# Softmax jobs of the two self-attention branches: the transposition of the probability tile moved from the tensor engine to DMAs through DRAM plus a vector-engine block transpose

A Trainium2 kernel in Tile, reviewed for correctness before it was run.

## The reference

~~~python
import math
import jax, jax.numpy as jnp
from jax import lax
import numpy as np
D_MODEL = 2048
BATCH = 1
SEQ = 256
DEPTH = 1
HEAD_DIM = 64
BLOCK_Q = 128
SWA_HEADS = 16
SWA_KV_HEADS = 2
SWA_WINDOW = 128
NSA_HEADS = 16
NSA_KV_HEADS = 2
CMP_BLOCK = 32
CMP_STRIDE = 16
CMP_HIDDEN = 256
SEL_BLOCK = 64
SEL_TOPK = 16
SEL_LOCAL = 2
NSA_WINDOW = 512
REL_BUCKETS = 32
REL_MAX_DIST = 4096
REL_HEADS = SWA_HEADS + NSA_HEADS
MEM_LEN = 256
XA_HEADS = 4
XA_HEAD_DIM = 128
D_FF = 4 * D_MODEL
DN_ALPHA = (2.0 * DEPTH) ** 0.25
DN_BETA = (8.0 * DEPTH) ** -0.25
LN_EPS = 1e-5
NEG_INF = -1e30
FORCE_SCORE = 1e4
SPLIT_SIZES = (SWA_HEADS * HEAD_DIM, SWA_KV_HEADS * HEAD_DIM, SWA_KV_HEADS * HEAD_DIM, NSA_HEADS * HEAD_DIM,
               NSA_KV_HEADS * HEAD_DIM, NSA_KV_HEADS * HEAD_DIM, NSA_KV_HEADS * HEAD_DIM,
               NSA_KV_HEADS * HEAD_DIM, NSA_KV_HEADS * HEAD_DIM, NSA_KV_HEADS * HEAD_DIM,
               3 * NSA_HEADS, 2 * D_MODEL)
VALUE_COLS = (False, False, True, False, False, True, False, True, False, True, False, False)
kernel_name = "hybrid_swa_sink_nsa_gated_deepnorm"
def layer_norm(x, g, b):
    xf = x.astype(jnp.float32)
    mu = xf.mean(-1, keepdims=True)
    var = jnp.square(xf - mu).mean(-1, keepdims=True)
    y = (xf - mu) * lax.rsqrt(var + LN_EPS) * g.astype(jnp.float32) + b.astype(jnp.float32)
    return y.astype(x.dtype)
def rel_bucket(dist):
    exact = REL_BUCKETS // 2
    d = jnp.maximum(dist, 0)
    log_ratio = jnp.log(jnp.maximum(d, 1).astype(jnp.float32) / exact) / math.log(REL_MAX_DIST / exact)
    large = jnp.minimum(exact + (log_ratio * (REL_BUCKETS - exact)).astype(jnp.int32), REL_BUCKETS - 1)
    return jnp.where(d < exact, d, large)
def band_blocks(t, n_prev):
    B, S = t.shape[:2]
    nb = S // BLOCK_Q
    blk = t.reshape((B, nb, BLOCK_Q) + t.shape[2:])
    pad = jnp.zeros((B, n_prev) + blk.shape[2:], t.dtype)
    padded = jnp.concatenate([pad, blk], axis=1)
    return jnp.concatenate([padded[:, j:j + nb] for j in range(n_prev + 1)], axis=2)
def swa_sink_attention(q, k, v, sinks, rel_table):
    B, S = q.shape[:2]
    nb = S // BLOCK_Q
    G = SWA_KV_HEADS
    R = SWA_HEADS // G
    n_prev = -(-(SWA_WINDOW - 1) // BLOCK_Q)
    C = (n_prev + 1) * BLOCK_Q
    qb = q.reshape(B, nb, BLOCK_Q, G, R, HEAD_DIM) * (HEAD_DIM ** -0.5)
    kc = band_blocks(k, n_prev)
    vc = band_blocks(v, n_prev)
    logits = jnp.einsum('bnqgrd,bnkgd->bngrqk', qb, kc, preferred_element_type=jnp.float32)
    qi = jnp.arange(BLOCK_Q)
    kj = jnp.arange(C)
    dist = qi[:, None] + n_prev * BLOCK_Q - kj[None, :]
    bias = rel_table[rel_bucket(dist)].astype(jnp.float32).transpose(2, 0, 1).reshape(G, R, BLOCK_Q, C)
    kpos = jnp.arange(nb)[:, None, None] * BLOCK_Q - n_prev * BLOCK_Q + kj
    mask = (dist >= 0) & (dist < SWA_WINDOW) & (kpos >= 0)
    logits = jnp.where(mask[None, :, None, None], logits + bias, NEG_INF)
    sink = jnp.broadcast_to(sinks.astype(jnp.float32).reshape(1, 1, G, R, 1, 1), logits.shape[:-1] + (1,))
    probs = jax.nn.softmax(jnp.concatenate([logits, sink], axis=-1), axis=-1)[..., :-1]
    out = jnp.einsum('bngrqk,bnkgd->bnqgrd', probs.astype(v.dtype), vc)
    return out.reshape(B, S, SWA_HEADS * HEAD_DIM)
def compress_tokens(t, pos_emb, w1, w2):
    B, S, G = t.shape[:3]
    nc = (S - CMP_BLOCK) // CMP_STRIDE + 1
    idx = jnp.arange(nc)[:, None] * CMP_STRIDE + jnp.arange(CMP_BLOCK)[None, :]
    blocks = t[:, idx] + pos_emb[:, None, :]
    flat = blocks.transpose(0, 1, 3, 2, 4).reshape(B, nc, G, CMP_BLOCK * HEAD_DIM)
    return jax.nn.gelu(flat @ w1) @ w2
def nsa_attention(q, k_cmp, v_cmp, k_sel, v_sel, k_win, v_win, gate_logits,
                  cmp_pos_k, cmp_w1_k, cmp_w2_k, cmp_pos_v, cmp_w1_v, cmp_w2_v, rel_table):
    B, S = q.shape[:2]
    G = NSA_KV_HEADS
    R = NSA_HEADS // G
    qg = q.reshape(B, S, G, R, HEAD_DIM) * (HEAD_DIM ** -0.5)
    pos = jnp.arange(S)
    tbl = rel_table.reshape(REL_BUCKETS, G, R)
    kc = compress_tokens(k_cmp, cmp_pos_k, cmp_w1_k, cmp_w2_k)
    vc = compress_tokens(v_cmp, cmp_pos_v, cmp_w1_v, cmp_w2_v)
    nc = kc.shape[1]
    c_start = jnp.arange(nc) * CMP_STRIDE
    dist_c = pos[:, None] - (c_start + CMP_BLOCK - 1)[None, :]
    mask_c = dist_c >= 0
    bias_c = tbl[rel_bucket(dist_c)].astype(jnp.float32).transpose(2, 3, 0, 1)
    logits_c = jnp.einsum('bsgrd,bcgd->bgrsc', qg, kc, preferred_element_type=jnp.float32) + bias_c
    p_c = jax.nn.softmax(jnp.where(mask_c, logits_c, NEG_INF), axis=-1) * mask_c
    o_c = jnp.einsum('bgrsc,bcgd->bsgrd', p_c.astype(vc.dtype), vc)
    nsel = S // SEL_BLOCK
    s_start = jnp.arange(nsel) * SEL_BLOCK
    overlap = ((c_start[:, None] < s_start[None, :] + SEL_BLOCK) &
               (c_start[:, None] + CMP_BLOCK > s_start[None, :])).astype(jnp.float32)
    score = jnp.einsum('bgrsc,cj->bgsj', p_c, overlap)
    qblk = pos // SEL_BLOCK
    jsel = jnp.arange(nsel)
    causal = s_start[None, :] <= pos[:, None]
    back = qblk[:, None] - jsel[None, :]
    forced = (jsel[None, :] == 0) | ((back >= 0) & (back < SEL_LOCAL))
    score = jnp.where(causal, jnp.where(forced, FORCE_SCORE, score), -1.0)
    top = min(SEL_TOPK, nsel)
    top_val, top_idx = lax.top_k(score, top)
    top_ok = top_val >= 0
    nb = S // BLOCK_Q
    ks_blocks = k_sel.reshape(B, nsel, SEL_BLOCK, G, HEAD_DIM).transpose(0, 3, 1, 2, 4)
    vs_blocks = v_sel.reshape(B, nsel, SEL_BLOCK, G, HEAD_DIM).transpose(0, 3, 1, 2, 4)
    n_prev = -(-(NSA_WINDOW - 1) // BLOCK_Q)
    P = n_prev * BLOCK_Q
    kw_pad = jnp.pad(k_win, ((0, 0), (P, 0), (0, 0), (0, 0)))
    vw_pad = jnp.pad(v_win, ((0, 0), (P, 0), (0, 0), (0, 0)))
    b_ix = jnp.arange(B)[:, None, None, None]
    g_ix = jnp.arange(G)[None, :, None, None]
    def block_fn(args):
        i, q_i, idx_i, ok_i = args
        qpos = i * BLOCK_Q + jnp.arange(BLOCK_Q)
        kg = ks_blocks[b_ix, g_ix, idx_i]
        vg = vs_blocks[b_ix, g_ix, idx_i]
        kpos = idx_i[..., None] * SEL_BLOCK + jnp.arange(SEL_BLOCK)
        dist = qpos[:, None, None] - kpos
        mask = ok_i[..., None] & (dist >= 0)
        bias = tbl[rel_bucket(dist), g_ix[..., None]].astype(jnp.float32)
        logits = jnp.einsum('bqgrd,bgqnkd->bgrqnk', q_i, kg, preferred_element_type=jnp.float32)
        logits = jnp.where(mask[:, :, None], logits + bias.transpose(0, 1, 5, 2, 3, 4), NEG_INF)
        shp = logits.shape
        p = jax.nn.softmax(logits.reshape(shp[:4] + (-1,)), axis=-1).reshape(shp)
        o_s = jnp.einsum('bgrqnk,bgqnkd->bqgrd', p.astype(vg.dtype), vg)
        kw = lax.dynamic_slice_in_dim(kw_pad, i * BLOCK_Q, P + BLOCK_Q, axis=1)
        vw = lax.dynamic_slice_in_dim(vw_pad, i * BLOCK_Q, P + BLOCK_Q, axis=1)
        kpos_w = i * BLOCK_Q - P + jnp.arange(P + BLOCK_Q)
        dist_w = qpos[:, None] - kpos_w[None, :]
        mask_w = (dist_w >= 0) & (dist_w < NSA_WINDOW) & (kpos_w[None, :] >= 0)
        bias_w = tbl[rel_bucket(dist_w)].astype(jnp.float32).transpose(2, 3, 0, 1)
        logits_w = jnp.einsum('bqgrd,bkgd->bgrqk', q_i, kw, preferred_element_type=jnp.float32) + bias_w
        p_w = jax.nn.softmax(jnp.where(mask_w, logits_w, NEG_INF), axis=-1)
        o_w = jnp.einsum('bgrqk,bkgd->bqgrd', p_w.astype(vw.dtype), vw)
        return o_s, o_w
    q_blocks = qg.reshape(B, nb, BLOCK_Q, G, R, HEAD_DIM).transpose(1, 0, 2, 3, 4, 5)
    idx_blocks = top_idx.reshape(B, G, nb, BLOCK_Q, top).transpose(2, 0, 1, 3, 4)
    ok_blocks = top_ok.reshape(B, G, nb, BLOCK_Q, top).transpose(2, 0, 1, 3, 4)
    o_s, o_w = lax.map(block_fn, (jnp.arange(nb), q_blocks, idx_blocks, ok_blocks))
    o_s = o_s.transpose(1, 0, 2, 3, 4, 5).reshape(B, S, G, R, HEAD_DIM)
    o_w = o_w.transpose(1, 0, 2, 3, 4, 5).reshape(B, S, G, R, HEAD_DIM)
    g = jax.nn.sigmoid(gate_logits).reshape(B, S, G, R, 3)
    out = g[..., 0:1] * o_c + g[..., 1:2] * o_s + g[..., 2:3] * o_w
    return out.reshape(B, S, NSA_HEADS * HEAD_DIM)
def hybrid_mixer(x, w_in, attn_sinks, rel_table, cmp_pos_k, cmp_w1_k, cmp_w2_k, cmp_pos_v, cmp_w1_v, cmp_w2_v,
                 w_branch_swa, w_branch_nsa, w_mix_out):
    B, S, _ = x.shape
    h = x @ w_in
    offsets = np.cumsum(SPLIT_SIZES)[:-1].tolist()
    (q_a, k_a, v_a, q_b, k_c, v_c, k_s, v_s, k_w, v_w, g_nsa, g_merge) = jnp.split(h, offsets, axis=-1)
    kv = lambda t, n: t.reshape(B, S, n, HEAD_DIM)
    y_a = swa_sink_attention(kv(q_a, SWA_HEADS), kv(k_a, SWA_KV_HEADS), kv(v_a, SWA_KV_HEADS),
                             attn_sinks, rel_table[:, :SWA_HEADS])
    y_b = nsa_attention(kv(q_b, NSA_HEADS), kv(k_c, NSA_KV_HEADS), kv(v_c, NSA_KV_HEADS),
                        kv(k_s, NSA_KV_HEADS), kv(v_s, NSA_KV_HEADS), kv(k_w, NSA_KV_HEADS), kv(v_w, NSA_KV_HEADS),
                        g_nsa, cmp_pos_k, cmp_w1_k, cmp_w2_k, cmp_pos_v, cmp_w1_v, cmp_w2_v,
                        rel_table[:, SWA_HEADS:])
    g_a, g_b = jnp.split(g_merge, 2, axis=-1)
    merged = jax.nn.sigmoid(g_a) * (y_a @ w_branch_swa) + jax.nn.sigmoid(g_b) * (y_b @ w_branch_nsa)
    return merged @ w_mix_out
def memory_cross_attention(x, mem, w_q, w_kv, w_o):
    B, S, _ = x.shape
    M = mem.shape[1]
    q = (x @ w_q).reshape(B, S, XA_HEADS, XA_HEAD_DIM) * (XA_HEAD_DIM ** -0.5)
    k, v = jnp.split(mem @ w_kv, 2, axis=-1)
    k = k.reshape(B, M, XA_HEADS, XA_HEAD_DIM)
    v = v.reshape(B, M, XA_HEADS, XA_HEAD_DIM)
    p = jax.nn.softmax(jnp.einsum('bshd,bmhd->bhsm', q, k, preferred_element_type=jnp.float32), axis=-1)
    o = jnp.einsum('bhsm,bmhd->bshd', p.astype(v.dtype), v).reshape(B, S, XA_HEADS * XA_HEAD_DIM)
    return o @ w_o
def squared_relu_mlp(x, w1, w2):
    return jnp.square(jax.nn.relu(x @ w1)) @ w2
def setup_inputs(seed: int = 0) -> dict:
    key = jax.random.key(seed)
    keys = iter(jax.random.split(key, 64))
    f32 = jnp.float32
    L = DEPTH
    def normal(shape, std):
        return jax.random.normal(next(keys), shape, f32) * std
    x = normal((BATCH, SEQ, D_MODEL), 1.0)
    mem = normal((BATCH, MEM_LEN, D_MODEL), 1.0)
    w_in = jnp.concatenate([normal((L, D_MODEL, n), D_MODEL ** -0.5 * (DN_BETA if is_v else 1.0))
                            for n, is_v in zip(SPLIT_SIZES, VALUE_COLS)], axis=-1)
    attn_sinks = normal((L, SWA_HEADS), 0.5)
    rel_bias_table = normal((REL_BUCKETS, REL_HEADS), 0.5)
    cmp_pos_k = normal((L, CMP_BLOCK, HEAD_DIM), 0.1)
    cmp_w1_k = normal((L, CMP_BLOCK * HEAD_DIM, CMP_HIDDEN), (CMP_BLOCK * HEAD_DIM) ** -0.5)
    cmp_w2_k = normal((L, CMP_HIDDEN, HEAD_DIM), CMP_HIDDEN ** -0.5)
    cmp_pos_v = normal((L, CMP_BLOCK, HEAD_DIM), 0.1)
    cmp_w1_v = normal((L, CMP_BLOCK * HEAD_DIM, CMP_HIDDEN), (CMP_BLOCK * HEAD_DIM) ** -0.5)
    cmp_w2_v = normal((L, CMP_HIDDEN, HEAD_DIM), CMP_HIDDEN ** -0.5)
    w_branch_swa = normal((L, SWA_HEADS * HEAD_DIM, D_MODEL), DN_BETA * (SWA_HEADS * HEAD_DIM) ** -0.5)
    w_branch_nsa = normal((L, NSA_HEADS * HEAD_DIM, D_MODEL), DN_BETA * (NSA_HEADS * HEAD_DIM) ** -0.5)
    w_mix_out = normal((L, D_MODEL, D_MODEL), DN_BETA * D_MODEL ** -0.5)
    ln1_g = 1.0 + normal((L, D_MODEL), 0.02)
    ln1_b = normal((L, D_MODEL), 0.02)
    xa_w_q = normal((L, D_MODEL, XA_HEADS * XA_HEAD_DIM), D_MODEL ** -0.5)
    xa_w_kv = jnp.concatenate([normal((L, D_MODEL, XA_HEADS * XA_HEAD_DIM), D_MODEL ** -0.5),
                               normal((L, D_MODEL, XA_HEADS * XA_HEAD_DIM), DN_BETA * D_MODEL ** -0.5)], axis=-1)
    xa_w_o = normal((L, XA_HEADS * XA_HEAD_DIM, D_MODEL), DN_BETA * (XA_HEADS * XA_HEAD_DIM) ** -0.5)
    ln2_g = 1.0 + normal((L, D_MODEL), 0.02)
    ln2_b = normal((L, D_MODEL), 0.02)
    mlp_w1 = normal((L, D_MODEL, D_FF), DN_BETA * D_MODEL ** -0.5)
    mlp_w2 = normal((L, D_FF, D_MODEL), DN_BETA * D_FF ** -0.5)
    ln3_g = 1.0 + normal((L, D_MODEL), 0.02)
    ln3_b = normal((L, D_MODEL), 0.02)
    return {"x": x, "mem": mem, "w_in": w_in, "attn_sinks": attn_sinks, "rel_bias_table": rel_bias_table,
            "cmp_pos_k": cmp_pos_k, "cmp_w1_k": cmp_w1_k, "cmp_w2_k": cmp_w2_k,
            "cmp_pos_v": cmp_pos_v, "cmp_w1_v": cmp_w1_v, "cmp_w2_v": cmp_w2_v,
            "w_branch_swa": w_branch_swa, "w_branch_nsa": w_branch_nsa, "w_mix_out": w_mix_out,
            "ln1_g": ln1_g, "ln1_b": ln1_b, "xa_w_q": xa_w_q, "xa_w_kv": xa_w_kv, "xa_w_o": xa_w_o,
            "ln2_g": ln2_g, "ln2_b": ln2_b, "mlp_w1": mlp_w1, "mlp_w2": mlp_w2,
            "ln3_g": ln3_g, "ln3_b": ln3_b}
def reference(x, mem, w_in, attn_sinks, rel_bias_table, cmp_pos_k, cmp_w1_k, cmp_w2_k, cmp_pos_v, cmp_w1_v,
              cmp_w2_v, w_branch_swa, w_branch_nsa, w_mix_out, ln1_g, ln1_b, xa_w_q, xa_w_kv, xa_w_o,
              ln2_g, ln2_b, mlp_w1, mlp_w2, ln3_g, ln3_b):
    h = x
    for l in range(DEPTH):
        mix = hybrid_mixer(h, w_in[l], attn_sinks[l], rel_bias_table, cmp_pos_k[l], cmp_w1_k[l], cmp_w2_k[l],
                           cmp_pos_v[l], cmp_w1_v[l], cmp_w2_v[l], w_branch_swa[l], w_branch_nsa[l], w_mix_out[l])
        h = layer_norm(DN_ALPHA * h + mix, ln1_g[l], ln1_b[l])
        xa = memory_cross_attention(h, mem, xa_w_q[l], xa_w_kv[l], xa_w_o[l])
        h = layer_norm(DN_ALPHA * h + xa, ln2_g[l], ln2_b[l])
        ff = squared_relu_mlp(h, mlp_w1[l], mlp_w2[l])
        h = layer_norm(DN_ALPHA * h + ff, ln3_g[l], ln3_b[l])
    return h
_drawn_inputs = setup_inputs
def setup_inputs(seed=0):
    import zlib
    import numpy as np
    out = dict(_drawn_inputs(seed))
    spreads = {}
    factors = {'attn_sinks': 39.261,
     'rel_bias_table': 5.092,
     'cmp_pos_k': 8.0,
     'cmp_w1_k': 8.0,
     'cmp_w2_k': 8.0,
     'cmp_pos_v': 8.0,
     'cmp_w1_v': 3.629,
     'cmp_w2_v': 3.193,
     'ln1_g': 2.709,
     'ln1_b': 2.882,
     'ln2_g': 7.899,
     'ln2_b': 7.478,
     'ln3_g': 8.401,
     'ln3_b': 8.21}
    for name, (base, spread) in spreads.items():
        noise = np.random.default_rng([zlib.crc32(name.encode()), seed]).standard_normal(out[name].shape)
        drawn = base * np.exp(spread * noise) if base else spread * noise
        out[name] = __import__('jax').numpy.asarray(drawn.astype(out[name].dtype))
    for name, factor in factors.items():
        out[name] = (out[name] * factor).astype(out[name].dtype)
    return out
~~~

## The kernel before

This version passed the check below.

Parts that the change does not touch are left out, as marked.

~~~python
import math
from contextlib import ExitStack
import numpy as np
import concourse.bass as bass
import concourse.tile as tile
from concourse import mybir
from concourse._compat import with_exitstack
from concourse.masks import make_identity
F32 = mybir.dt.float32
F32R = mybir.dt.float32r
AF = mybir.ActivationFunctionType
OP = mybir.AluOpType
AX = mybir.AxisListType.X
PSUM = bass.MemoryType.PSUM
P = 128
S = 256
D = 2048
KD = D // P
NEG = -1e30
EPS = 1e-5
ALPHA = 2.0 ** 0.25
GELU_C = math.sqrt(2.0 / math.pi)
COL_QA, COL_KA, COL_VA, COL_QB = 0, 1024, 1152, 1280
COL_KC, COL_KS = 2304, 2560
COL_GA, COL_GB = 3120, 5168
RAW_BUFS = 5
AHEAD = 3
CMP_AT = 7
CHUNK = 1072
SPLIT = 1152
# ... lines 31 to 47 left out
class Side:
# ... lines 49 to 54 left out
    def phase(self, which):
        if which == "pe":
            self.slots += 1
        if which == "pe" and self.jobs and (self.slots % 2 or self.jobs[0][1] not in ("swa", "nsa")):
            gen, label = self.jobs.pop(0)
            self.add(gen, label)
# ... lines 61 to 67 left out
    def require(self, *labels):
        while any(i[1] in labels for i in self.active) or any(j[1] in labels for j in self.jobs):
            self.phase("ev")
            self.phase("pe")
    def take(self, name):
        while name in self.locks:
            yield "pe"
        self.locks.add(name)
    def give(self, name):
        self.locks.remove(name)
@with_exitstack
def layer(ctx: ExitStack, tc: tile.TileContext, x, mem, w_in, attn_sinks, rel_bias_table,
# ... lines 80 to 87 left out
    const = ctx.enter_context(tc.tile_pool(name="const", bufs=1))
    stream = ctx.enter_context(tc.tile_pool(name="stream", bufs=1))
    big = ctx.enter_context(tc.tile_pool(name="big", bufs=1))
    psum = ctx.enter_context(tc.tile_pool(name="psum", bufs=1, space=PSUM))
    def slot(i, shape, dt, name):
        return big.tile(shape, dt, tag=f"T{i}", name=name)
    def bank(tag, name, shape=(P, 512), bufs=None):
        return psum.tile(list(shape), F32, tag=tag, name=name, bufs=bufs or (4 if tag == "acc" else 1))
    idle = const.tile([P, 2], F32R, name="idle")
# ... lines 97 to 103 left out
    ident = const.tile([P, P], F32, name="ident")
    make_identity(nc, ident)
    ones = const.tile([P, 2], F32, name="ones")
    rowmask, mhalf = ones[:, 0:1], ones[:, 1:2]
    nc.vector.memset(rowmask, 1.0)
    nc.vector.memset(rowmask[0:31], 0.0)
    sinks = const.tile([P, 16], F32, name="sinks")
    nc.vector.memset(mhalf, -0.5)
    stats = const.tile([P, 9, 6], F32, name="stats")
    mv = const.tile([P, 2, 2], F32, name="mv")
    rstd = const.tile([P, 2, 2], F32, name="rstd")
# ... lines 115 to 120 left out
    def emit_load():
        c = state["load"]
        raw = stream.tile([P, CHUNK], F32, tag="raw", name="raw", bufs=RAW_BUFS)
        for j, (dst, src) in enumerate(chunks[c].loads):
            (nc.scalar if c == 0 and 0 < j < 3 else nc.sync).dma_start(out=dst(raw), in_=src)
        raws[c] = raw
        state["load"] += 1
# ... lines 128 to 130 left out
    def split_tile(t):
        first = state["split"] == 0
        if first and t == "h":
            stream.tile([P, 120], F32, tag="pad0", name="pad0")
        new = stream.tile([P, SPLIT], F32R, tag=t, name=t, bufs=AHEAD + 1)
        if first:
            stream.tile([P, 64 if t == "h" else 320], F32, tag="pad" + t, name="pad" + t)
# ... lines 138 to 155 left out
    def run_chunks():
        for i, ch in enumerate(chunks):
            if ch.pre:
                ch.pre()
# ... lines 160 to 165 left out
            if ch.post:
                ch.post()
                emit_splits(ahead)
                emit_loads()
            side.phase("pe")
    def row_src(w, k, n0, n):
        return w[k * P:(k + 1) * P, n0:n0 + n]
    def mm_x(acc, xh, xl, h, l, cols, first, last, ends=None):
# ... lines 174 to 180 left out
        for s in range(2):
            for lhs, rhs in ((xh, h), (xh, l), (xl, h)):
                for b, (c0, c1) in enumerate(cols):
                    nc.tensor.matmul(acc[s, b], lhsT=lhs(s), rhs=rhs[:, c0:c1], start=False,
                                     stop=lhs is xl and (s, b) == ends)
    def mm_w(acc, xh, xl, h, l, first, last, opens=None, closes=None, cols=None):
        for t, a in enumerate(acc):
            c0 = cols[t] if cols else t * P
            c = slice(c0, c0 + P)
# ... lines 190 to 194 left out
    def block_x(w, kt, n0, n, lhs, evac, tags=("acc",) * 4, pre=None, pres=None, with_split=None, rows_last=0, extra=(),
# ... lines 196 to 201 left out
        for k0 in range(0, kt, a_k):
            def mm(h, l, k0=k0):
# ... lines 204 to 206 left out
                if rows_last and k0 >= kt - rows_last:
# ... lines 208 to 212 left out
                    if k0 == kt - 1:
                        if halves and rows_last < kt:
                            evac.add(1, nb - 1, box["acc"][1, nb - 1])
                        for s in range(2):
                            for b in range(nb):
                                if halves and (s, b) == (1, nb - 1):
                                    for i, tag in enumerate(halves):
                                        a = bank(tag, "acc")[:, :bw // 2]
                                        mm_rows(held, s, b, a, i * bw // 2)
# ... lines 222 to 278 left out
    def copy_any(out_, in_, scale=None):
        flip["n"] ^= 1
        if flip["n"]:
            if scale is None:
                nc.scalar.copy(out_, in_)
            else:
                nc.scalar.mul(out_, in_, scale)
        else:
            if scale is None:
                nc.vector.tensor_copy(out_, in_)
            else:
                nc.vector.tensor_scalar(out_, in_, scale, None, op0=OP.mult)
    def hilo(h_ap, l_ap, src, scale=None):
        if scale is None:
            nc.scalar.copy(h_ap, src)
            nc.vector.tensor_sub(l_ap, src, fp(h_ap))
        else:
            nc.scalar.mul(h_ap, src, scale)
            nc.vector.scalar_tensor_tensor(l_ap, src, scale, fp(h_ap), op0=OP.mult, op1=OP.subtract)
    def transpose_pairs(src, parts, pairs, tag):
        for m in pairs:
            if tag == "mi":
                yield from side.take(tag)
            ps = bank(tag, "tr")
            for k in range(2):
                for s in range(2):
                    c = (2 * m + k) * P
                    nc.tensor.transpose(ps[:, (2 * k + s) * P:(2 * k + s + 1) * P], src[:, s, c:c + P], ident)
            yield "ev"
            hilo(parts.part(0, 2 * m, 2 * m + 2), parts.part(1, 2 * m, 2 * m + 2), ps.rearrange("p (k s) -> p k s", k=2))
            if tag == "mi":
                side.give(tag)
            yield "pe"
    pa_cm = tc.tile_pool(name="pa", bufs=1, reuse_waits="tile")
    pa = pa_cm.__enter__()
    xraw = slot(5, [P, 2, D], F32, "xraw")
    def parts_tile(i, name):
        return slot(i, [P, KD // 2, 2, S], F32R, name)
    xk = Parts(parts_tile(0, "xt0"), parts_tile(1, "xt1"))
    def x_cols(c0, c1):
        return xraw[:, :, c0:c1], x[:, c0:c1].rearrange("(s p) n -> p s n", p=P)
    nc.sync.dma_start(out=x_cols(0, P)[0], in_=x_cols(0, P)[1])
    early = slot(3, [P, 4096], F32, "early")
    kraw = early[:, :768].rearrange("p (i s) -> p i s", i=3)
    oneh, umsk, usb = (early[:32, 768 + 384 * i:1152 + 384 * i] for i in range(3))
    posd = [early[:32, 1920 + P * i:2048 + P * i] for i in range(2)]
    w2k = early[:, 2944:3200].rearrange("p (k n) -> p k n", k=2)
    hr = early[:, 3200:3712].rearrange("p (k g h c) -> p k g h c", k=2, g=2, h=4)
    w2v = early[:, 3712:3840].rearrange("p (k n) -> p k n", k=2)
    ht = early[:, 3840:3904].rearrange("p (t c) -> p t c", t=2)
    post = early[:, 3904:3968].rearrange("p (i c) -> p i c", i=2)
    tab = early[:32, 3968:4000]
    sel = early[:, 4000:4032]
    nc.gpsimd.memset(hr, 0.0)
    udram = tc.dram_tile([32, 384], F32, name="udram")
    memd = tc.dram_tile([P, KD, 8, 32], F32, name="memd")
    tbias = {}
    def load_bias(u):
        t = pa.tile([P, 4, S], F32, tag="tbias", name="tbias", bufs=2)
        ud = udram
        nc.gpsimd.dma_start(out=t, in_=bass.AP(tensor=ud.tensor, offset=ud.offset + 4 * u * 384,
                                               ap=[[1, P], [384, 4], [1, S]]))
        tbias[u] = t
    def small_start():
        for _ in range(8):
            yield "pe"
        yield from side.take("mi")
        ps = bank("mi", "ups")
        nc.tensor.matmul(ps[:32, :384], lhsT=tab, rhs=oneh, start=True, stop=True)
        for i in range(2):
            nc.tensor.transpose(ps[:, 384 + 32 * i:416 + 32 * i], posd[i], ident[:32, :32])
        yield "ev"
        nc.vector.tensor_add(usb, ps[:32, :384], umsk)
        nc.vector.tensor_copy(post, ps[:, 384:448].rearrange("p (i j) -> p i j", i=2))
        side.give("mi")
        nc.gpsimd.dma_start(out=udram, in_=usb)
        yield "pe"
        yield "ev"
        load_bias(0)
        load_bias(1)
    vs = pa.tile([P, 2, 3, 2, P], F32R, name="vs")
    kah = pa.tile([P, 2, S], F32R, name="kah")
    kal = pa.tile([P, 2, S], F32R, name="kal")
    ksh = pa.tile([P, 2, 512], F32R, name="ksh")
    ksl = pa.tile([P, 2, 512], F32R, name="ksl")
    blk = slot(2, [P, 2, KD, 32], F32, "blk")
    bst = slot(4, [P, KD, P], F32R, "bst")
    for i in range(4):
        nc.gpsimd.tensor_copy(sel[32 * i:32 * i + 32], ident[32 * i:32 * i + 32, 32 * i:32 * i + 32])
    nc.gpsimd.memset(blk, 0.0)
    hid = {}
    vcs = pa.tile([P, 2, P], F32R, name="vcs")
    bdh = pa.tile([P, 4, P], F32R, name="bdh")
    bdl = pa.tile([P, 4, P], F32R, name="bdl")
    gt = pa.tile([P, 2, 48], F32, name="gt")
    kc = pa.tile([P, 2, 2, 16], F32R, name="kc")
    nc.gpsimd.memset(fp(bdh), 0.0)
    nc.gpsimd.memset(fp(bdl), 0.0)
    small = {5: [(tab, rel_bias_table), (oneh, onehot), (umsk, umask)],
             6: [(t, pos[0].unsqueeze(1).to_broadcast([32, 2, 64])) for t, pos in zip(posd, (cmp_pos_k, cmp_pos_v))]
             + [(sinks, attn_sinks[0:1, :].to_broadcast([P, 16]))],
             7: [(w2k[:, :, j * 64:(j + 1) * 64], cmp_w2_k[0].rearrange("(k p) d -> p k d", p=P)) for j in range(2)]
             + [(w2v, cmp_w2_v[0].rearrange("(k p) d -> p k d", p=P))]}
    def kv_loads(k):
        rows = w_in[k * P:(k + 1) * P]
        own = [(lambda r: r[:, 128:944], rows[:, COL_KC:COL_KC + 816]),
               (lambda r: r[:, 0:128], rows[:, COL_KA:COL_KA + 128]),
               (lambda r: r[:, 944:1072], rows[:, COL_VA:COL_VA + 128])]
        pieces = {1: (1,), 2: (2,), 3: (3,), 4: (4,), 6: (5,), 8: (6,), 10: (7,)}.get(k, ())
        more = [x_cols(S * m, S * m + S) for m in pieces] + small.get(k, []) if k else [x_cols(P, S)]
        more = [(lambda r, t=t: t, src) for t, src in more]
        return own + more
    KEYS = (464, 496)
# ... lines 392 to 405 left out
    def stacks():
        for i, (kh, kl, c0) in enumerate(((kah, kal, 0), (ksh, ksl, 0), (ksh, ksl, S))):
            for g in range(2):
                src = kraw[64 * g:64 * g + 64, i, :]
# ... lines 410 to 419 left out
    def compress_blocks():
        cps = cbox["c"]
        for i in range(2):
            v = cps[:, i * S:(i + 1) * S].rearrange("p (c j t) -> p t j c", j=8, t=2)
            pv = post[:, i, :].rearrange("p (j t) -> p t j", t=2)
            for g in range(2):
# ... lines 426 to 432 left out
                yield "ev"
            hilo(bst[:, :, 64 * i:64 * i + 32], bst[:, :, 64 * i + 32:64 * i + 64], blk[:, i])
            yield "ev"
    def evac_c(acc):
        for t in range(2):
            for b, c0, n in ((0, 0, 2), (2, 304, 1)):
                v = acc[f"x{t}"][:, c0:c0 + n * P].rearrange("p (b g d) -> p b g d", b=n, g=2)
                hilo(vs[:, t, b:b + n, :, 0:64], vs[:, t, b:b + n, :, 64:128], v)
            nc.scalar.activation(gt[:, t], acc[f"x{t}"][:, 256:304], AF.Tanh, scale=0.5)
        nc.scalar.copy(kraw[:, 2, :], acc["w1"][:, :S])
# ... lines 443 to 451 left out
    def x_tile(k):
        ps = bank("pt", "xtr")
        for s in range(2):
            nc.tensor.transpose(ps[:, s * P:(s + 1) * P], xraw[:, s, k * P:(k + 1) * P], ident)
        hilo(xk.part(0, k, k + 1), xk.part(1, k, k + 1), ps[:, :S].unsqueeze(1))
    def make_c():
        for k in range(KD):
# ... lines 459 to 499 left out
    def compress():
# ... lines 501 to 503 left out
        nc.vector.tensor_copy(hs_[:, S:], hid["ps"][:, S:])
        yield "pe"
        yield from side.take("mi")
        ps = [bank("mi", "hidt"), bank("pt", "hidt")]
        for i in range(2):
            r = slice(64 * i, 64 * i + 64)
# ... lines 510 to 519 left out
        nc.vector.tensor_mul(hq, hq, hx)
        yield "pe"
        yield "ev0"
        nc.scalar.activation(hq, hq, AF.Tanh, scale=GELU_C)
# ... lines 524 to 528 left out
        for _ in range(3):
            yield "pe"
        yield from side.take("mi")
        ps = bank("mi", "kvc")
# ... lines 533 to 536 left out
                nc.tensor.matmul(ps[:, 64 + 64 * g:128 + 64 * g],
                                 lhsT=hr[:, t, g].rearrange("p h c -> p (h c)"), rhs=w2v[:, t, :],
                                 start=t == 0, stop=t == 1)
        yield "ev"
        side.give("mi")
        hilo(kc[:, :, 0, :], kc[:, :, 1, :], two(ps[:, :32]), 0.0625)
        hilo(vcs[:, :, 0:64], vcs[:, :, 64:128], two(ps[:, 64:192]), 0.5)
    qraw = {}
    def evac_q(i, j, tiles):
        if j == 0:
            qraw[i] = slot(5 - i, [P, 8, S], F32, f"qraw{i}")
        for b, t in enumerate(tiles):
            copy_any(qraw[i][:, 4 * j + 2 * b:4 * j + 2 * b + 2, :], two(t))
        return qraw[i]
    def stack_q(qs, raw):
        for b in range(4):
            for e in range(2):
                if qs is qs_b:
                    yield "ev1"
                elif e == 0:
                    yield "ev"
                src = raw[64 * e:64 * e + 64, 2 * b:2 * b + 2, :]
                h_ap = qs[64 * e:64 * e + 64, 4 * b + e:4 * b + e + 3:2, :]
                l_ap = qs[64 * (1 - e):64 * (1 - e) + 64, 4 * b + e:4 * b + e + 3:2, :]
                nc.scalar.copy(h_ap, src)
                nc.vector.tensor_sub(l_ap, src, fp(h_ap))
    qs_a = qs_b = None
    yt = {}
    class Unit:
        pass
    def unit(u):
        n = Unit()
        n.u, n.nsa, n.g, n.h0 = u, u >= 4, (u % 4) // 2, 4 * (u % 4)
        n.qs = qs_b if n.nsa else qs_a
        n.o = {}
        return n
    def o_bank(n, s):
        n.o[s] = bank(("mi", "o")[s], "o")
        return n.o[s]
    def softmax_job(n, s, qk, regions, order, pv, gate=None, sink=None, first=False, stop=False, done=False, last=False):
        yield "pe"
        lg = bank("lg", "lg")
        for c, w, h, rh, rl in qk:
            o = lg[:, c:c + w]
            if len(rh.shape) == 3:
                o = two(o)
            q = n.qs[:, n.h0 + h, s * P:(s + 1) * P]
            nc.tensor.matmul(o, lhsT=q, rhs=rh, start=True, stop=False)
            nc.tensor.matmul(o, lhsT=q, rhs=rl, start=False, stop=True)
        yield "ev"
        nr = len(regions)
        st = pa.tile([P, 4, 4], F32, tag="st", name="st", bufs=5)
        mx, nm, sm, es = (st[:, i, :nr] for i in range(4))
        p = pa.tile([P, 512], F32, tag="p", name="p", bufs=4)
        for i, (c, w, h) in enumerate(regions):
            nc.vector.tensor_tensor_reduce(p[:, c:c + w], lg[:, c:c + w], tbias[n.u][:, h, :w][:, ::-1], 1.0, -3e38,
                                           OP.add, OP.max, mx[:, i:i + 1])
        if last and n.u + 2 < 8:
            load_bias(n.u + 2)
        if sink:
            sk = sinks[:, n.h0 + sink[0]:n.h0 + sink[1]]
            nc.vector.tensor_max(mx, mx, sk)
        nc.vector.tensor_scalar(nm, mx, -1.0, None, op0=OP.mult)
        if sink:
            nc.vector.tensor_add(es, sk, nm)
        yield "ev0"
        for i, (c, w, h) in enumerate(regions):
            nc.scalar.activation(p[:, c:c + w], p[:, c:c + w], AF.Exp, bias=nm[:, i:i + 1], accum_out=sm[:, i:i + 1])
        if sink:
            nc.scalar.activation(es, es, AF.Exp)
        yield "ev0"
        if sink:
            nc.vector.tensor_add(sm, sm, es)
        nc.vector.reciprocal(sm, sm)
        if gate is not None:
            smv = two(sm) if len(gate.shape) == 3 else sm
            nc.vector.tensor_mul(smv, smv, gate)
        pr = p.rearrange("p (r w) -> p r w", r=nr)
        nc.gpsimd.tensor_mul(pr, pr, sm.unsqueeze(2).to_broadcast([P, nr, 512 // nr]))
        yield "pe"
        pt = bank("pt", "pt")
        for i, b in enumerate(order):
            nc.tensor.transpose(pt[:, i * P:(i + 1) * P], p[:, b * P:(b + 1) * P], ident)
        yield "ev"
        pth = pa.tile([P, 512], F32R, tag="pth", name="pth", bufs=2)
        ptl = pa.tile([P, 512], F32R, tag="ptl", name="ptl", bufs=2)
        hilo(pth, ptl, pt)
        yield "pe"
        o = o_bank(n, s) if first else n.o[s]
        for i, (c, w, v, oc) in enumerate(pv):
            nc.tensor.matmul(o[:, oc:oc + w], lhsT=v, rhs=pth[:, c:c + w], start=first and i == 0, stop=False)
            nc.tensor.matmul(o[:, oc:oc + w], lhsT=v, rhs=ptl[:, c:c + w], start=False, stop=stop and i == len(pv) - 1)
        if done:
            yield "ev"
            name = "b" if n.nsa else "a"
            if name not in yt:
                t = slot(2 if n.nsa else 5, [P, 2, 8, S], F32R, "yt")
                yt[name] = (t[:, 0], t[:, 1])
            yl = pa.tile([64, 512], F32, tag="yl", name="yl", bufs=1)
            y = pa.tile([P, 2, P], F32, tag="y", name="y", bufs=1)
            nc.scalar.copy(yl, o[64:128, :])
            yield "ev1"
            for e in range(2):
                a, b = (t.rearrange("p (k e q) -> p e k q", k=2, e=2)[:, e] for t in (o[0:64, :], yl))
                nc.vector.tensor_add(y[64 * e:64 * e + 64], a, b)
            yield "ev1"
            k0 = 2 * (n.u % 4)
            th, tl = yt[name]
            hilo(th[:, k0:k0 + 2, s * P:(s + 1) * P], tl[:, k0:k0 + 2, s * P:(s + 1) * P], y)
    def swa_unit(u):
        n = unit(u)
        g = n.g
        for hp in range(2):
            hh = (2 * hp, 2 * hp + 1)
            side.job(softmax_job(
                n, 1, [(i * S, S, h, kah[:, g, :], kal[:, g, :]) for i, h in enumerate(hh)],
                [(i * S, S, h) for i, h in enumerate(hh)], (0, 2, 1, 3),
                [(t * S, S, vs[:, t, 2, g, :], hp * S) for t in range(2)],
                sink=(2 * hp, 2 * hp + 2), first=hp == 0, stop=hp == 1, done=hp == 1), "swa")
        side.job(softmax_job(
            n, 0, [(h * P, P, h, kah[:, g, :P], kal[:, g, :P]) for h in range(4)],
            [(h * P, P, h) for h in range(4)], range(4), [(0, 512, vs[:, 0, 2, g, :], 0)],
            sink=(0, 4), first=True, stop=True, done=True, last=True), "swa")
    def cmp_job(n):
        yield "pe"
        g = n.g
        lg = bank("lg", "lgc")
        for s in range(2):
            for h in range(4):
                nc.tensor.matmul(lg[:, (4 * s + h) * 32:(4 * s + h + 1) * 32], lhsT=n.qs[:, n.h0 + h, s * P:(s + 1) * P],
                                 rhs=kc[:, g].rearrange("p a c -> p (a c)"), start=True, stop=True)
        yield "ev"
        p = pa.tile([P, 2, 4, 32], F32, tag="pc", name="pc", bufs=1)
        nc.gpsimd.memset(p, NEG)
        lv = lg[:, :S].rearrange("p (s h a c) -> p a s h c", s=2, h=4, a=2)
        t = tbias[n.u]
        for s, w in ((0, 7), (1, 15)):
            d = p[:, s, :, 0:w]
            nc.vector.tensor_add(d, lv[:, 1, s, :, 0:w], t[:, :, 0:16 * w:16][:, :, ::-1])
            nc.vector.tensor_add(d, lv[:, 0, s, :, 0:w], d)
        pv = p.rearrange("p s h c -> p (s h) c")
        cm = pa.tile([P, 3, 8], F32, tag="cm", name="cm", bufs=1)
        nc.vector.reduce_max(cm[:, 0], pv, axis=AX)
        nc.vector.tensor_sub(pv, pv, cm[:, 0].unsqueeze(2).to_broadcast([P, 8, 32]))
        yield "ev0"
        pf = p.rearrange("p s h c -> p (s h c)")
        nc.scalar.activation(pf, pf, AF.Exp)
        yield "ev0"
        nc.vector.reduce_sum(cm[:, 1], pv, axis=AX)
        nc.vector.reciprocal(cm[:, 1], cm[:, 1])
        nc.vector.tensor_mul(cm[:, 1].rearrange("p (s h) -> p s h", s=2), cm[:, 1].rearrange("p (s h) -> p s h", s=2),
                             gt.rearrange("p s (h j) -> p j s h", j=3)[:, 0, :, n.h0:n.h0 + 4])
        nc.vector.tensor_mul(cm[:, 1, 0:4], cm[:, 1, 0:4], rowmask.to_broadcast([P, 4]))
        nc.gpsimd.tensor_mul(pv, pv, cm[:, 1].unsqueeze(2).to_broadcast([P, 8, 32]))
        yield "pe"
        pt = bank("pt", "ptc")
        for s in range(2):
            nc.tensor.transpose(pt[:, s * P:(s + 1) * P], pf[:, P * s:P * s + P], ident)
        yield "ev"
        ptt = pa.tile([P, 512], F32, tag="p", name="ptt", bufs=4)
        nc.scalar.copy(ptt[:, :S], pt[:, :S])
        for s in (1, 0):
            yield "evb"
            for h in range(4):
                r = slice(32 * h, 32 * h + 32)
                hilo(bdh[r, h, :], bdl[r, h, :], ptt[r, s * P:(s + 1) * P])
            yield "pe"
            o = o_bank(n, s)
            for part in (bdh, bdl):
                nc.tensor.matmul(o, lhsT=vcs[:, g, :], rhs=part.rearrange("p h q -> p (h q)"), start=part is bdh,
                                 stop=False)
    def nsa_unit(u):
        n = unit(u)
        g = n.g
        side.job(cmp_job(n), "nsa")
        for b in range(2):
            for hp in range(2):
                hh = (2 * hp, 2 * hp + 1)
                cols = slice(b * S, b * S + S)
                side.job(softmax_job(
                    n, 1, [(i * S, S, h, ksh[:, g, cols], ksl[:, g, cols]) for i, h in enumerate(hh)],
                    [(i * S, S, h) for i, h in enumerate(hh)], (0, 2, 1, 3),
                    [(t * S, S, vs[:, t, b, g, :], hp * S) for t in range(2)],
                    gate=gt[:, 1].rearrange("p (h j) -> p j h", j=3)[:, 1 + b, n.h0 + 2 * hp:n.h0 + 2 * hp + 2],
                    stop=b == 1 and hp == 1, done=b == 1 and hp == 1), "nsa")
        def rk(t):
            return two(t[:, g, :])[:, :, :P]
        for hp in range(2):
            hh = (2 * hp, 2 * hp + 1)
            side.job(softmax_job(
                n, 0, [(i * S, S, h, rk(ksh), rk(ksl)) for i, h in enumerate(hh)],
                [((2 * i + b) * P, P, h) for i, h in enumerate(hh) for b in range(2)], (0, 2, 1, 3),
                [(b * S, S, vs[:, 0, b, g, :], hp * S) for b in range(2)],
                gate=gt[:, 0].rearrange("p (h j) -> p h j", j=3)[:, n.h0 + 2 * hp:n.h0 + 2 * hp + 2, 1:3],
                stop=hp == 1, done=hp == 1, last=hp == 1), "nsa")
    def evac_qa(tiles):
        raw = evac_q(0, 1, tiles)
        def begin():
            nonlocal qs_a
            qs_a = slot(2, [P, 16, S], F32R, "qs_a")
            yield from stack_q(qs_a, raw)
            yield "pe"
            yield "pe"
            for u in range(4):
                swa_unit(u)
        side.add(begin(), "swa")
    def evac_qb(tiles):
        raw = evac_q(1, 1, tiles)
        def begin():
            nonlocal qs_b
            qs_b = slot(3, [P, 16, S], F32R, "qs_b")
            yield from stack_q(qs_b, raw)
            yield "ev"
# ... lines 750 to 754 left out
    evac_first.add(len(chunks) - 1)
    block_w(w_in, COL_QA, 512, xk, lambda tiles: evac_q(0, 0, tiles), tags=("lg", "pt"))
    block_w(w_in, COL_QA + 512, 512, xk, evac_qa)
    for i, ch in enumerate(make_cmp()):
        chunks.insert(KD + CMP_AT + 1 + 2 * i, ch)
    block_w(w_in, COL_QB, 512, xk, lambda tiles: evac_q(1, 0, tiles), pre=lambda: side.require("stacks"))
# ... lines 761 to 766 left out
    def pairs_of(n0, tiles):
        return [(slice(n0 // P + 2 * b, n0 // P + 2 * b + 2), two(t)) for b, t in enumerate(tiles)]
    def evac_ga(n0):
        def evac(tiles):
# ... lines 771 to 780 left out
    def load_rows(dst, src):
        for c in range(0, D, 512):
            yield "ev"
            nc.sync.dma_start(out=dst[:, :, c:c + 512], in_=src[:, c:c + 512].rearrange("(s p) n -> p s n", p=P))
    def place_blocks():
        for k in range(KD):
            for a in range(4):
                yield "ev"
                c = k * P + 32 * a
                nc.sync.dma_start(out=memd[32 * a:32 * a + 32, k], in_=mem[:, c:c + 32].rearrange("(b j) i -> j b i", j=32))
    def load_blocks():
        for k in range(0, KD, 4):
            yield "ev"
            nc.sync.dma_start(out=box["memraw"][:, k:k + 4].rearrange("p k (b i) -> p k b i", i=32), in_=memd[:, k:k + 4])
    def swap_pools():
        side.require("swa", "nsa", "stacks")
        pa_cm.__exit__(None, None, None)
        box["pbcm"] = tc.tile_pool(name="pb", bufs=1, reuse_waits="tile")
        pb = box["pb"] = box["pbcm"].__enter__()
        side.require("blocks")
        box["memraw"] = pb.tile([P, KD, S], F32, tag="memraw", name="memraw")
# ... lines 802 to 809 left out
    def evac_bb(n0):
        def evac(tiles):
# ... lines 812 to 818 left out
            def g():
                yield "ev"
                box["mt"].tiles.append(parts_tile(5 if n0 else 3, f"mt{n0}"))
                for j in range(n0 // P, n0 // P + 8, 2):
                    hilo(box["mt"].part(0, j, j + 2), box["mt"].part(1, j, j + 2), m[:, j:j + 2])
                    yield "ev"
            side.add(g(), f"mt{n0}")
# ... lines 826 to 841 left out
    def begin_mix():
# ... lines 843 to 846 left out
        box["kt"] = pb.tile([P, 4, S], F32, name="kt")
        box["v"] = pb.tile([P, 2, 512], F32, name="v")
        box["qt"] = pb.tile([P, 4, S], F32, name="qt")
        box["oth"] = pb.tile([P, 4, S], F32R, name="oth")
        box["otl"] = pb.tile([P, 4, S], F32R, name="otl")
        def memt():
            for _ in range(6):
                yield "pe"
            me.tiles.append(parts_tile(4, "met0"))
            side.require("mt1024")
# ... lines 857 to 859 left out
            for k in range(0, KD + 2, 2):
                if k:
                    hilo(me.part(0, k - 2, k), me.part(1, k - 2, k), two(t[k - 2]))
                if k < KD:
                    t[k] = box["pb"].tile([P, 512], F32, tag="xp", name="memt", bufs=3)
# ... lines 865 to 913 left out
    def norm_t(ss, c0, w, tag):
        ps = bank(tag, "ntr")
        for i, s in enumerate(ss):
            for k in range(w // P):
                nc.tensor.transpose(ps[:, i * w + k * P:i * w + (k + 1) * P], box["res"][:, s, c0 + k * P:c0 + (k + 1) * P],
                                    ident)
        return ps
    def norm_c(ss, c0, w, ps):
        k0, k1 = c0 // P, (c0 + w) // P
        for i, s in enumerate(ss):
            rows = slice(s * P, (s + 1) * P)
            hilo(hk.part(0, k0, k1)[:, :, rows], hk.part(1, k0, k1)[:, :, rows],
                 ps[:, i * w:(i + 1) * w].rearrange("p (k s) -> p k s", s=P))
    def norm_rest(items, tags):
        yield "pe"
        for j, (ss, c, w) in enumerate(items):
            ps = norm_t(ss, c, w, tags[j % len(tags)])
            yield "ev"
            norm_c(ss, c, w, ps)
            if j + 2 < len(items):
                for s in items[j + 2][0]:
                    norm_a(s, *items[j + 2][1:])
            yield "pe"
    def mk(k):
        return box["mt"](k)
    def after_mix(s, b):
# ... lines 940 to 945 left out
        def g():
# ... lines 947 to 952 left out
            yield "ev"
            yield from norm_rest(items, ("lg", "pt"))
        side.add(g(), "ln1")
    def mix_pre():
# ... lines 957 to 964 left out
    chunks[-8].pre = mix_pre
    block_x(w_mix_out[0], KD, 1024, 1024, mk, evac_res(1024, 2 * ALPHA, after_mix), tags=("lg", "pt", "o", "mi"),
            pre=mix_half)
    def evac_t(name, scale):
        def evac(tiles):
            for b, t in enumerate(tiles):
                copy_any(box[name][:, 2 * b:2 * b + 2, :], two(t), scale)
            if name == "qt":
# ... lines 973 to 980 left out
    def xa_job(h):
        pb = box["pb"]
        yield "pe"
        lg = bank("lg", "xlg")
        for s in range(2):
# ... lines 986 to 988 left out
        st = pb.tile([P, 3, 2], F32, tag="xst", name="xst", bufs=4)
        p = pb.tile([P, 2, S], F32, tag="xp", name="xp", bufs=3)
# ... lines 991 to 996 left out
        for s in range(2):
            nc.vector.tensor_scalar(p[:, s], p[:, s], st[:, 2, s:s + 1], None, op0=OP.mult)
        yield "pe"
        pt = bank("pt", "xpt")
        for s in range(2):
            for m in range(2):
                nc.tensor.transpose(pt[:, (2 * m + s) * P:(2 * m + s + 1) * P], p[:, s, m * P:(m + 1) * P], ident)
        yield "ev"
        ptt = pb.tile([P, 2, S], F32, tag="xptt", name="xptt", bufs=4)
        copy_any(ptt, two(pt))
        if h == 2:
            yield "pe"
            yield "ev"
        yield "pe"
        o = bank("mi" if h == 3 else "o", "xo")
        for m in range(2):
            nc.tensor.matmul(o[:, :S], lhsT=box["v"][:, m, h * P:(h + 1) * P], rhs=ptt[:, m, :], start=m == 0, stop=m == 1)
        yield "ev"
        hilo(box["oth"][:, h, :], box["otl"][:, h, :], o[:, :S])
    def kspare(j):
        if j == 0:
            box["kspare"] = box["pb"].tile([P, 4, 1024], F32R, tag="memraw", name="kspare")
# ... lines 1019 to 1021 left out
    for j in range(2):
        chunks[c0 + j].extra = lambda j=j: kspare(j)
    for i, b in enumerate((1, 2, 2, 1)):
        chunks[c0 - 2 + i].boost = b
    block_x(xa_w_kv[0], KD, 512, 256, me, evac_v(0))
# ... lines 1027 to 1033 left out
    def after_wo(s, b, n=4):
# ... lines 1035 to 1043 left out
        keep_warm(3, "mi")
        ps = norm_t((1,), 0, 256, "pt")
        keep_warm(2, "mi")
        norm_early(1, 256, 256)
# ... lines 1048 to 1051 left out
        def g():
# ... lines 1053 to 1055 left out
            for c in range(512, D, 512):
                items += [((0,), c, 512), ((1,), c, 512)]
            yield from norm_rest(items, ("lg", "pt"))
        side.add(g(), "ln2")
        box["pbcm"].__exit__(None, None, None)
        box["pccm"] = tc.tile_pool(name="pc", bufs=1, reuse_waits="tile")
# ... lines 1062 to 1066 left out
    def mlp_tiles(f):
        if f == 0:
            side.require("ln2")
            box["a"] = [slot(1, [P, KD, S], F32, "a0"), slot(3, [P, KD, S], F32, "a1"),
                        slot(5, [P, KD, S], F32, "a2"), box["pc"].tile([P, KD, S], F32, name="a3")]
# ... lines 1072 to 1075 left out
    def spare(j):
        if j == 0:
            box["spare"] = box["pb"].tile([P, 4, 1024], F32R, tag="memraw", name="spare")
# ... lines 1079 to 1081 left out
    def evac_a(f):
        def evac(tiles):
            mlp_tiles(f)
            for b, t in enumerate(tiles):
                r = box["pc"].tile([P, 512], F32, tag="relu", name="relu", bufs=2)
# ... lines 1087 to 1089 left out
        return evac
    alt = ("lg", "pt", "o", "mi")
    for f in range(8):
        block_w(mlp_w1[0], 1024 * f, 1024, hk, evac_a(f), tags=alt if f % 2 else ("acc",) * 4)
    ahl = {}
    def split_a(k0, n):
        for k in range(k0, k0 + n):
            h = box["pc"].tile([P, S], F32R, tag="ah", name="ah", bufs=7)
            l = box["pc"].tile([P, S], F32R, tag="al", name="al", bufs=7)
# ... lines 1099 to 1106 left out
    def store(s, c0, w):
        nc.sync.dma_start(out=out[s * P:(s + 1) * P, c0:c0 + w], in_=box["res"][:, s, c0:c0 + w])
    def finish(s, b, n=4):
        if b == 3:
# ... lines 1111 to 1125 left out
    block_x(mlp_w2[0], 64, 1024, 1024, lambda k: ahl[k], evac_res(1024, ALPHA, finish), tags=alt, with_split=split_a, halves=("acc", "acc"),
            rows_last=6, extra=[lambda: [box["pc"].tile([P, 1024], F32R, tag=f"{t}x", name=f"{t}x", bufs=2)
                                         for t in "hl"]] * 2)
    emit_loads()
    def x_side():
        yield "pe"
        for m in range(1, 8):
            if m > 2:
                yield "pe"
            ps = bank("lg" if m % 2 else "pt", "xtr")
            for k in range(2):
                for s in range(2):
                    c = (2 * m + k) * P
                    nc.tensor.transpose(ps[:, (2 * k + s) * P:(2 * k + s + 1) * P], xraw[:, s, c:c + P], ident)
            yield "ev"
            hilo(xk.part(0, 2 * m, 2 * m + 2), xk.part(1, 2 * m, 2 * m + 2), ps.rearrange("p (k s) -> p k s", k=2))
            yield "pe"
    keep_warm(7, "mi")
    x_tile(0)
# ... lines 1145 to 1149 left out
_INS = ["x", "mem", "w_in", "attn_sinks", "rel_bias_table", "cmp_pos_k", "cmp_w1_k", "cmp_w2_k", "cmp_pos_v",
        "cmp_w1_v", "cmp_w2_v", "w_branch_swa", "w_branch_nsa", "w_mix_out", "ln1_g", "ln1_b", "xa_w_q", "xa_w_kv",
        "xa_w_o", "ln2_g", "ln2_b", "mlp_w1", "mlp_w2", "ln3_g", "ln3_b"]
_BUCKET_STARTS = (16, 23, 32, 46, 64, 91, 128, 182)
def _shape_constants():
    dist = np.arange(384) - 127
    onehot = np.zeros((32, 384), np.float32)
    for i, d in enumerate(dist):
        if 0 <= d < S:
            onehot[d if d < 16 else 15 + sum(d >= s for s in _BUCKET_STARTS), i] = 1.0
# ... lines 1160 to 1163 left out
def kernel(**inputs):
# ... lines 1165 to 1169 left out
    for name, a in inputs.items():
        a = np.ascontiguousarray(a)
        arrays[f"in_{name}_dram"] = a
        args.append(nc.dram_tensor(f"in_{name}_dram", a.shape, mybir.dt.from_np(a.dtype), kind="ExternalInput").ap())
    args.append(nc.dram_tensor("out_0_dram", (1, S, D), F32, kind="ExternalOutput").ap())
# ... lines 1175 to 1179 left out
~~~

## The change

The change takes the four 128×128 fp32 transposes per softmax job off the tensor engine. Each normalised tile `p` is written to one of four rotating DRAM buffers as 32×32 blocks and read back into `pm` with its blocks already exchanged. One vector-engine block transpose into the `pt` bank then finishes the transposition. The old `order` permutation moves into the access patterns of the hi/lo split, and the `p` tag gives up one buffer to pay for `pm`.

~~~diff
--- before.py
+++ after.py
@@ -331,8 +331,10 @@
     sel = early[:, 4000:4032]
     nc.gpsimd.memset(hr, 0.0)
     udram = tc.dram_tile([32, 384], F32, name="udram")
     memd = tc.dram_tile([P, KD, 8, 32], F32, name="memd")
+    pdram = [tc.dram_tile([16, 32, 4, 32], F32, name=f"pdram{i}") for i in range(4)]
+    box2 = {"n": 0}
     tbias = {}
     def load_bias(u):
         t = pa.tile([P, 4, S], F32, tag="tbias", name="tbias", bufs=2)
         ud = udram
@@ -586,9 +588,9 @@
         yield "ev"
         nr = len(regions)
         st = pa.tile([P, 4, 4], F32, tag="st", name="st", bufs=5)
         mx, nm, sm, es = (st[:, i, :nr] for i in range(4))
-        p = pa.tile([P, 512], F32, tag="p", name="p", bufs=4)
+        p = pa.tile([P, 512], F32, tag="p", name="p", bufs=3)
         for i, (c, w, h) in enumerate(regions):
             nc.vector.tensor_tensor_reduce(p[:, c:c + w], lg[:, c:c + w], tbias[n.u][:, h, :w][:, ::-1], 1.0, -3e38,
                                            OP.add, OP.max, mx[:, i:i + 1])
         if last and n.u + 2 < 8:
@@ -613,15 +615,26 @@
             nc.vector.tensor_mul(smv, smv, gate)
         pr = p.rearrange("p (r w) -> p r w", r=nr)
         nc.gpsimd.tensor_mul(pr, pr, sm.unsqueeze(2).to_broadcast([P, nr, 512 // nr]))
         yield "pe"
+        pd = pdram[box2["n"] % 4]
+        box2["n"] += 1
+        for i in range(4):
+            nc.sync.dma_start(out=pd[:, :, i].rearrange("a r c -> r a c"),
+                              in_=p[32 * i:32 * i + 32, :].rearrange("r (a c) -> r a c", c=32))
+        yield "pe"
+        pm = pa.tile([P, 512], F32, tag="pm", name="pm", bufs=1)
+        nc.sync.dma_start(out=pm.rearrange("p (b n) -> p b n", b=4),
+                          in_=pd.rearrange("(b j) r i c -> (j r) b (i c)", b=4))
+        yield "pe"
+        yield "ev"
         pt = bank("pt", "pt")
-        for i, b in enumerate(order):
-            nc.tensor.transpose(pt[:, i * P:(i + 1) * P], p[:, b * P:(b + 1) * P], ident)
-        yield "ev"
+        nc.vector.transpose(pt, pm)
+        if order[1] == 2:
+            pt = pt.rearrange("p (a b n) -> p b a n", a=2, b=2)
         pth = pa.tile([P, 512], F32R, tag="pth", name="pth", bufs=2)
         ptl = pa.tile([P, 512], F32R, tag="ptl", name="ptl", bufs=2)
-        hilo(pth, ptl, pt)
+        hilo(*[t.rearrange("p (b a n) -> p b a n", a=2, b=2) if order[1] == 2 else t for t in (pth, ptl)], pt)
         yield "pe"
         o = o_bank(n, s) if first else n.o[s]
         for i, (c, w, v, oc) in enumerate(pv):
             nc.tensor.matmul(o[:, oc:oc + w], lhsT=v, rhs=pth[:, c:c + w], start=first and i == 0, stop=False)
@@ -692,9 +705,9 @@
         pt = bank("pt", "ptc")
         for s in range(2):
             nc.tensor.transpose(pt[:, s * P:(s + 1) * P], pf[:, P * s:P * s + P], ident)
         yield "ev"
-        ptt = pa.tile([P, 512], F32, tag="p", name="ptt", bufs=4)
+        ptt = pa.tile([P, 512], F32, tag="p", name="ptt", bufs=3)
         nc.scalar.copy(ptt[:, :S], pt[:, :S])
         for s in (1, 0):
             yield "evb"
             for h in range(4):
~~~

## The check

The check is the build for the chip, then a run in the instruction-level simulator with its race detector on. The run must end, and the outputs must be finite and agree with the reference within bounds. The ways it can end:

A. it passes
B. a data race: two accesses to the same memory (SBUF, PSUM or DRAM) that nothing orders, a PSUM bank conflict among them
C. a semaphore race: a wait that different increments can meet, or an increment or clear that is not ordered with a wait and can change what the wait sees
D. deadlock or hang: instructions wait on each other for ever, whether the build finds the cycle, the simulator stops, or the run times out
E. NaN or inf turns up in an output or on the way
F. wrong values: finite, but they differ from the reference by more than the check allows
G. a read of memory that was never written or still holds another tile's data, or an access out of bounds
H. the build refuses the kernel: no space, an operand or instruction that the hardware rules do not allow, or a check of the builder such as low-precision accumulation
I. the chip stops the program with an error

## The review, before the run

**Layout.** The target is `pt[32j+c, 128b+32i+r] = p[32i+r, 128b+32j+c]`.
- The four writes give `pd[a, r, i, c] = p[32i+r, 32a+c]`.
- The read `"(b j) r i c -> (j r) b (i c)"` gives `pm[32j+r, 128b+32i+c] = pd[4b+j, r, i, c]`, which is `p[32i+r, 128b+32j+c]`.
- Transposing each 32×32 block in place then gives the target.
- The strides of `pd` are 4096, 128, 32 and 1. `(j r)` merges because 4096 = 32·128, and `(i c)` merges to 128 contiguous elements.
- All 16·32·4·32 elements are written before the read, and the regions cover all 512 columns of `p`, so no byte is unwritten.

**Order.** `order` is `(0, 2, 1, 3)` or `range(4)`. For the first, the source view takes block 2a+b and the destination view takes block 2b+a, so `pth` receives blocks 0, 2, 1, 3 as before. `evac_c` already passes views with three free dimensions to `hilo`.

**DRAM ordering.** `pd` is written and read on `nc.sync`, and the read needs all four writes to have landed. `memd` is already used this way by `place_blocks` and `load_blocks`, with strided writes and a later read, so dependencies on DRAM tiles are tracked. A `pd` is rewritten four jobs later. That is a write after read on the same tracked tile.

**SBUF.** `p` goes from 4 to 3 buffers and `pm` adds one tile of the same 2 KiB per partition, so the pool does not grow.

**Slots of `p`.** Jobs start every second "pe" slot. Taking one "ev" step per slot, a softmax job starting at slot 0 allocates `p` after slot 0 and sends it out at slot 3. Two tiles are normally live. Beside a `cmp_job`, `ptt` makes three, which just fits.

**Slots of `pm`.** It is loaded at slot 4 and consumed in the "ev" after slot 5. The next job loads its own at slot 6, so one buffer suffices in code order.

**The `pt` bank, the least trusted place.** The job before a `cmp_job` now reaches its vector transpose in the "ev" right after `cmp_job` writes `ptc`.
- The code order becomes: the `ptc` write, the older job's `pt` write, then the copy `ptt <- ptc` that frees the bank.
- With one buffer, the older job must wait for a copy that the code emits later.
- With strict code order on the scalar engine this would be a cycle, since the older job's `pth` copy stands first. Ready work may be reordered, however.
- The `ptt` copy needs only `ptc` and a `p` slot. Earlier `p` slots are freed by DMA, which depends on the `pd` read four jobs before.
- Nothing in that chain needs the blocked `pt`, so no cycle closes.

**Accumulation order.** Softmax jobs keep equal length, so they stay in order. `cmp_job` writes `n.o[1]` at its slot 5 and the first dependent PV comes at slot 8, later than before. The "mi" output of the previous unit is read by slot 5 and reopened at slot 6. `swap_pools` drains "swa" and "nsa" before `pa` closes. Consumers in the omitted lines are presumably guarded by `require` too, though that cannot be seen.

**Instruction rules.** The Trainium skill (VectorE: DVE Perf Modes) says the vector transpose works on independent 32×32 blocks, which is what the layout assumes. Its table names SBUF as the destination, while here it is PSUM. The skill's PSUM page allows vector writes of 4-byte types, and `pt` is fp32. A builder refusal is the main remaining doubt. The DMAs neither cast nor touch PSUM, and their last dimension is contiguous.

**Numerics.** The data movement should be exact, and the same hi/lo split follows. `tensor_sub` reads one PSUM operand and one SBUF operand, as before.

**Cost.** These DMAs share the sync queue with the weight stream and may stall it. That affects time, not results.

Chances: A 0.74, B 0.05, C 0.01, D 0.06, E 0.01, F 0.04, G 0.02, H 0.06, I 0.01.

Forecast: A

## The result

The version deadlocked.

~~~text
DeadlockException: Deadlock detected!
Tile pt_3153 (needed by I-3154, InstStreamTranspose from kernel.py::631) is waiting for a slot of tag 'pt' (without tag= or offset=, a tile's tag is its name) of pool 'psum' (bufs=1); all of that tag's slots are held by ptc_3147.
Tile raw_3167 (needed by I-3168, InstDMACopy from kernel.py::125) is waiting for a slot of tag 'raw' (without tag= or offset=, a tile's tag is its name) of pool 'stream' (bufs=5); all of that tag's slots are held by raw_2906, raw_2954, raw_3015, raw_3062, raw_3121.
If the tiles on a line above must be live at the same time, raise bufs= for their tag or give some of them another tag.
  line 1188, in kernel: with tile.TileContext(nc) as tc:
~~~

## The repair

A later version passed the same check. Against the failing version:

~~~diff
--- before.py
+++ after.py
@@ -696,19 +696,19 @@
         nc.scalar.activation(pf, pf, AF.Exp)
         yield "ev0"
         nc.vector.reduce_sum(cm[:, 1], pv, axis=AX)
         nc.vector.reciprocal(cm[:, 1], cm[:, 1])
         nc.vector.tensor_mul(cm[:, 1].rearrange("p (s h) -> p s h", s=2), cm[:, 1].rearrange("p (s h) -> p s h", s=2),
                              gt.rearrange("p s (h j) -> p j s h", j=3)[:, 0, :, n.h0:n.h0 + 4])
         nc.vector.tensor_mul(cm[:, 1, 0:4], cm[:, 1, 0:4], rowmask.to_broadcast([P, 4]))
         nc.gpsimd.tensor_mul(pv, pv, cm[:, 1].unsqueeze(2).to_broadcast([P, 8, 32]))
         yield "pe"
-        pt = bank("pt", "ptc")
+        pt = bank("lg", "ptc")
         for s in range(2):
             nc.tensor.transpose(pt[:, s * P:(s + 1) * P], pf[:, P * s:P * s + P], ident)
         yield "ev"
         ptt = pa.tile([P, 512], F32, tag="p", name="ptt", bufs=3)
         nc.scalar.copy(ptt[:, :S], pt[:, :S])
         for s in (1, 0):
             yield "evb"
             for h in range(4):
                 r = slice(32 * h, 32 * h + 32)
~~~

## Why

**The fault.** Tag `pt` has one buffer, because `bank` gives `bufs or (4 if tag == "acc" else 1)`. `softmax_job` and `cmp_job` share it, and the change moved the moment at which a softmax job opens it.

Before the change both kinds of job opened the bank in a "pe" step and drained it in the next "ev". Both generators have the same prefix of yields ("pe", "ev", "ev0", "ev0", "pe"), and `phase` starts "swa" and "nsa" jobs only when `self.slots % 2` is non-zero. Two neighbouring jobs were therefore at least two slots apart at this bank.

The change puts two more `yield "pe"` and a `yield "ev"` in front of `pt = bank("pt", "pt")`. That delays a softmax job by two slots, which is the smallest spacing between jobs. Number the older job's start as slot 0 and take, as the review did, one "ev" step per slot, since the lines that run these steps are left out. A `cmp_job` started at slot 2 opens `ptc` in the "pe" of slot 5. The older softmax job reaches `nc.vector.transpose(pt, pm)` in the "ev" of slot 5. `cmp_job` copies `ptc` out in that same "ev".

**The message.** `ptc_3147` comes before `pt_3153` in code order, so `ptc` takes the only slot first. I-3154, the vector transpose, must wait until `ptc` is released. The reader that releases it is `nc.scalar.copy(ptt[:, :S], pt[:, :S])`.

If the older job runs first within the "ev" step, its `hilo` is emitted before that copy, and `hilo` begins with `nc.scalar.copy(h_ap, src)`. On the scalar engine the order is then:
- the `pth` copy, which needs I-3154;
- behind it the `ptt` copy, which would release `ptc`.

I-3154 waits for the `ptt` copy, the `ptt` copy stands behind the `pth` copy, and the `pth` copy waits for I-3154. That is a cycle.

The second line is most likely a consequence. `raw_3167` comes after `pt_3153`, and its five holders come before `ptc_3147`. Their release probably needs engines that had already stopped; the splitting code is left out.

**The repair.** One line changes: `bank("pt", "ptc")` becomes `bank("lg", "ptc")`. After it, the `pt` users among these jobs are softmax jobs, and each opens and drains the bank within one "ev" step.

By the same count `lg` is free when `ptc` needs it. Softmax and `cmp_job` logits are written in a "pe" at even slots (2, 4, 6) and read in the "ev" of the same slot. `ptc` lives from "pe" to "ev" of slot 5. This is a cure, because the two lifetimes no longer share a bank, and the later version passes the whole check.

The repair leaves the DRAM round trip, `pm`, the cut of `p` to three buffers, the PSUM destination of the vector transpose and the `raw` ring untouched. None of them had to change for the check to pass.

**What is not settled.** The message does not say which instruction still held `ptc_3147`. That the `ptt` copy stood behind the `pth` copy is inferred. Two things support it: the message names no tile waiting for tag `p`, and no other obstacle to that copy can be seen. The body of `phase` that orders jobs within a step is left out. Which unit's `cmp_job` was involved is not shown either.

## On a chip

The build stops here, so no program reaches a chip. If the order inferred above were issued there with the waits it needs, it would hang: the Trainium skill (TensorE: Matmul & The Clock Gate) gives the scalar and vector queues as strict FIFO, so the copy that frees the bank could not pass the one waiting in front of it. No such run is shown.

## The review in hindsight

The review found the place and the order of events, and even wrote down the likely cycle: "With strict code order on the scalar engine this would be a cycle, since the older job's `pth` copy stands first." It then dropped it with "Ready work may be reordered, however." and "Nothing in that chain needs the blocked `pt`, so no cycle closes." It gave D 0.06 and forecast A.

The unchecked step was treating a reordering as one that must happen. Both copies are pinned to one engine in the code: `hilo` starts with `nc.scalar.copy(h_ap, src)`, and `cmp_job` calls `nc.scalar.copy(ptt[:, :S], pt[:, :S])`. No line makes the second go first, and `tc.manual_schedule()` keeps each engine's instructions in the order written.

Comparing with the version before would have argued for more weight on D. There, by the same count, every softmax or `cmp_job` use of `pt` was drained before the next one opened the bank. The change interleaved two of these uses on a one-buffer tag, without needing to.

The review named a builder refusal as the main remaining doubt. The repaired version keeps the vector transpose into PSUM and passes. The layout, the `order` views and the buffer counts of `p` and `pm` are unchanged in the passing version.

## What to carry to other kernels

When a change delays one stage of a software pipeline, list every user of each one-buffer tag in code order. Check that the last reader of each tile is emitted before the next user's first write. Where an engine's order is fixed, as by `tc.manual_schedule()`, and a release is emitted after a later user's instructions on the same engine, count it as a deadlock until shown otherwise; do not rely on the scheduler to hoist the release. A delay equal to the spacing between jobs is one place where two users can meet, and moving one to a bank that is free in that step was enough here.
